# A change to a kernel

A Trainium2 kernel in raw Bass. Each change is traced through the code before it is run; then its result is given, and at the end why.

## The inputs

From the reference program:

~~~python
D_MODEL = 1024
BATCH = 1
SEQ = 1024
DEPTH = 1
D_MIX = 2 * D_MODEL
D_SSM = D_MIX // 2
SSM_HEAD_DIM = 64
SSM_HEADS = D_SSM // SSM_HEAD_DIM
SSM_GROUPS = 2
SSM_HEADS_PER_GROUP = SSM_HEADS // SSM_GROUPS
D_STATE = 128
D_CONV = 5
CHUNK = 128
D_XBC = D_SSM + 2 * SSM_GROUPS * D_STATE
D_ATTN = D_MIX - D_SSM
ATTN_HEADS = 8
ATTN_HEAD_DIM = D_ATTN // ATTN_HEADS // 2
ATTN_V_DIM = 2 * ATTN_HEAD_DIM
Q_BLOCK = 128
D_IN_PROJ = D_SSM + D_XBC + 2 * SSM_HEADS + 4 * D_ATTN
ALPHA = (2.0 * DEPTH) ** 0.25
BETA = (8.0 * DEPTH) ** -0.25
LN_EPS = 1e-5
RMS_EPS = 1e-5
_first_inputs = first_inputs
_narrow_inputs = first_inputs
CHUNK_2 = 64
D_MIX_2 = D_MODEL
HEAD_DIM = 64
GROUP_W = D_MIX_2 // 4
A_GROUPS = GROUP_W // HEAD_DIM
A_BLOCK = 128
B_HEADS = GROUP_W // HEAD_DIM
B_PREV_CHUNKS = 8
B_BAND = (B_PREV_CHUNKS + 1) * CHUNK_2
REL_CLIP = 128
C_HEADS = GROUP_W // HEAD_DIM
IDX_HEADS = 8
IDX_DIM = 64
TOPK_MAX = 256
T5_BUCKETS = 32
T5_MAX_DIST = 128
N_MEM = 256
def setup_inputs(seed=0):
    out = dict(first_inputs(seed))
    for name, value in second_inputs(seed + 1).items():
        if name != "x":
            out[name + "_2"] = value
    for name, value in third_inputs(seed + 2).items():
        if name != "x":
            out[name + "_3"] = value
    return out
def setup_inputs(seed=0):
    import zlib
    import numpy as np
    out = dict(_drawn_inputs(seed))
    spreads = {}
    factors = {'sinks_3': 2.82, 'norm_mlp_g_3': 2.714}
    for name, (base, spread) in spreads.items():
        noise = np.random.default_rng([zlib.crc32(name.encode()), seed]).standard_normal(out[name].shape)
        drawn = base * np.exp(spread * noise) if base else spread * noise
        out[name] = __import__('jax').numpy.asarray(drawn.astype(out[name].dtype))
    for name, factor in factors.items():
        out[name] = (out[name] * factor).astype(out[name].dtype)
    return out
~~~

## The kernel

This version passes the check below. Parts that the changes do not touch are left out, as marked.

~~~python
import math
from contextlib import ExitStack
import concourse.bass as bass
from concourse import mybir
P = 128
D = 1024
S = 1024
ST = S // P
KT = D // P
F32 = mybir.dt.float32
F32R = mybir.dt.float32r
ALU = mybir.AluOpType
# ... lines 13 to 37 left out
def shape_constants(np):
    eye = np.eye(P, dtype=np.float32)
# ... lines 40 to 57 left out
S_LEN = S
# ... lines 59 to 76 left out
    def at(self, name, n):
        return self[name], n + (TAKEN_OVER[name][1] if name in TAKEN_OVER else 0)
# ... lines 79 to 85 left out
    def __init__(self, S, name, lanes, order=()):
        self.sems, self.values, self.n = [S[f"{name}{i}"] for i in range(lanes)], [0] * lanes, 0
        self.order = list(order)
        self.at = {x: (self.sems[i % lanes], 16 * (i // lanes + 1)) for i, x in enumerate(self.order)}
    def start(self, e, name, out, in_):
        lane = self.n % len(self.sems)
        if self.values[lane]:
            e.wait_ge(self.sems[lane], self.values[lane])
        e.dma_start(out, in_).then_inc(self.sems[lane], 16)
        self.n, self.values[lane] = self.n + 1, self.values[lane] + 16
        if self.order:
            assert self.order[self.n - 1] == name, (self.order[self.n - 1], name)
        self.at[name] = (self.sems[lane], self.values[lane])
    def __getitem__(self, name):
        return self.at[name]
class Space:
    def __init__(self, nc, prefix, start, end):
        self.nc, self.prefix, self.at, self.end = nc, prefix, start, end
    def take(self, name, shape, dtype=F32):
        n = 4
        for k in shape[1:]:
            n *= k
        t = self.nc.alloc_sbuf_tensor_at(f"{self.prefix}_{name}", shape, dtype, offset=self.at)
        self.at += (n + 31) // 32 * 32
        assert self.at <= self.end, (self.prefix, name, self.at, self.end)
        return t[tuple(slice(None) for _ in shape)]
    def several(self, name, count, shape, dtype=F32):
        return [self.take(f"{name}{i}", shape, dtype) for i in range(count)]
# ... lines 114 to 124 left out
def columns(w, c0, n):
    return w[:, c0:c0 + n].rearrange("(k p) n -> p k n", p=P)
def products(pe, out, pairs):
    for i, (lhsT, rhs) in enumerate(pairs):
        last = pe.matmul(out, lhsT, rhs, start=i == 0, stop=i == len(pairs) - 1)
    return last
def natural(pe, out, xT, st, w, c0, n, more=()):
    return products(pe, out, [(xT[:, k, st * P:(st + 1) * P], w[:, k, c0:c0 + n]) for k in range(KT)] + list(more))
def flipped(pe, out, xT, s0, n, w, c0, m):
    return products(pe, out, [(w[:, k, c0:c0 + m], xT[:, k, s0:s0 + n]) for k in range(KT)])
def flipped_pair(pe, pair, xT, w, c0, m=P):
    for half in range(2):
        last = flipped(pe, pair[0:m, half * 512:(half + 1) * 512], xT, half * 512, 512, w, c0, m)
    return last
def transposed(pe, bank, blocks, eye):
    for i, b in enumerate(blocks):
        n = b.shape[0]
        last = pe.transpose(bank[:, i * P:i * P + n], b, eye[0:n, 0:n])
    return last
def parts_products(pe, out, pairs):
    n, i = 3 * len(pairs), 0
    for lhsT, rhs in pairs:
        for x, y in ((lhsT[0], rhs[0]), (lhsT[0], rhs[1]), (lhsT[1], rhs[0])):
            last = pe.matmul(out, x, y, start=i == 0, stop=i == n - 1)
            i += 1
    return last
# ... lines 151 to 179 left out
    sp, S, L, dr, m = K.sp, K.S, K.loads, K.dr, K.p1
# ... lines 181 to 191 left out
    for st in range(1, 3):
# ... lines 193 to 198 left out
    for st in range(3, ST):
# ... lines 200 to 208 left out
    a, S, m = K.a, K.S, K.p1
# ... lines 210 to 214 left out
    v, S, m = K.v, K.S, K.p1
    v.wait_ge(S["nw_hi"], item + 1)
    v.tensor_tensor(m.wlo[item % 4], m.stage[item % 2], m.whi[item % 4], ALU.subtract).then_inc(S["nw_lo"], 1)
def dve_norm(K):
    v, S, m = K.v, K.S, K.p1
# ... lines 220 to 225 left out
    def turned_lo(st):
        v.wait_ge(S["ln_hi"], st + 1)
        cols = slice(st * P, (st + 1) * P)
# ... lines 229 to 238 left out
    for st in range(ST):
# ... lines 240 to 258 left out
        w, st = n // ST, n % ST
        if st in (2, 4) and w + 1 < len(NAT) and 2 * (w + 1) + (st == 4) >= 4:
# ... lines 261 to 264 left out
    a, S, m = K.a, K.S, K.p1
# ... lines 266 to 273 left out
    for st in range(ST):
        a.wait_ge(S["ln_turned"], st + 1)
        a.activation(K.hThi[:, :, st * P:(st + 1) * P], by_k(K.pair[3]), ACT.Copy).then_inc(S["ln_hi"], 1)
        if st in (1, 2):
# ... lines 278 to 281 left out
        w, st = n // ST, n % ST
# ... lines 283 to 287 left out
def pe_norm(K):
    pe, S, m = K.pe, K.S, K.p1
    pe.wait_ge(*K.loads["eye"])
    def job(n):
        w, st = n // ST, n % ST
# ... lines 293 to 298 left out
        cols = slice(st * P, (st + 1) * P)
# ... lines 300 to 304 left out
    for st in range(ST):
# ... lines 306 to 316 left out
    g, S, m = K.g, K.S, K.p1
    g.wait_ge(S["half"], 1)
    def saved(n):
        w, half = NAT[n // ST]
# ... lines 321 to 324 left out
    for st in range(ST):
# ... lines 326 to 340 left out
    for st in range(ST - 3, ST):
# ... lines 342 to 368 left out
def item_quarter(K, n, pair, q):
    half, ks = q // 2, range(4 * (q % 2), 4 * (q % 2) + 4)
    ss = slice(half * 512, (half + 1) * 512)
# ... lines 372 to 379 left out
    sp, S, L, dr, m = K.sp, K.S, K.loads, K.dr, K.p2
# ... lines 381 to 398 left out
    pe, S, m = K.pe, K.S, K.p2
# ... lines 400 to 443 left out
    a, S, m = K.a, K.S, K.p2
# ... lines 445 to 495 left out
def dve_conv(K):
    v, S, vs, m = K.v, K.S, K.vs, K.p2
# ... lines 498 to 504 left out
    for raw in m.raw:
# ... lines 506 to 531 left out
    for r in range(12):
# ... lines 533 to 544 left out
        raw, acc = m.raw[r % 2], m.acc[r % 3]
# ... lines 546 to 568 left out
    g, S, m = K.g, K.S, K.p2
# ... lines 570 to 587 left out
        at = []
# ... lines 589 to 597 left out
    pe, S = K.pe, K.S
# ... lines 599 to 606 left out
        last = item_quarter(K, n, K.pair[0], q)
# ... lines 608 to 610 left out
    a, S, qk = K.a, K.S, K.p3.qk
# ... lines 612 to 620 left out
def dve_quarters(K, ks):
    v, S = K.v, K.S
    for k in ks:
        x = k // 2
        if k % 2:
# ... lines 626 to 628 left out
            hi, lo = K.p3.qk[x % 3]
# ... lines 630 to 635 left out
def sp_scan(K):
    sp, S, L, m = K.sp, K.S, K.loads, K.p3
# ... lines 638 to 658 left out
    def parts(x):
        cols = slice(x % 2 * 512, (x % 2 + 1) * 512)
        sp.wait_ge(S["qk_lo"], x + 1)
        for part in range(2):
# ... lines 663 to 685 left out
    pe, S, m = K.pe, K.S, K.p3
# ... lines 687 to 689 left out
        last = pe.matmul(K.pair[3][:, k * P:(k + 1) * P], m.y[c % 2][:, k * P:(k + 1) * P], m.diag[k // 4], start=True, stop=True)
    last.then_inc(S["sc_m"], 1)
def pe_scan(K):
    pe, S, m = K.pe, K.S, K.p3
# ... lines 694 to 731 left out
        for half in range(2):
# ... lines 733 to 779 left out
    a, S, m = K.a, K.S, K.p3
# ... lines 781 to 784 left out
        for part, (table, mask) in enumerate(((K.dtA_hi, K.upper), (K.dtA_lo, K.upper), (K.dtA_hi, K.lower))):
# ... lines 786 to 835 left out
    g, S, m = K.g, K.S, K.p3
# ... lines 837 to 888 left out
    v, S, lq = K.v, K.S, K.p4.lq
# ... lines 890 to 900 left out
    v, S, vs, m = K.v, K.S, K.vs, K.p3
# ... lines 902 to 938 left out
        half = slice(gr * 512, (gr + 1) * 512)
# ... lines 940 to 1017 left out
    S = K.S
# ... lines 1019 to 1022 left out
    for part in range(2):
        e.wait_ge(*K.loads[("qk_out", HALVES - 1, part)])
UNITS = A_HEADS * ST
def sp_att(K):
    sp, S, L, dr, m = K.sp, K.S, K.loads, K.dr, K.p4
# ... lines 1028 to 1045 left out
        for part in range(2):
# ... lines 1047 to 1049 left out
    for half in range(2):
        cols = slice(half * 512, (half + 1) * 512)
# ... lines 1052 to 1060 left out
def pe_att(K):
    pe, S, m = K.pe, K.S, K.p4
    pe.wait_ge(S["sc_exp"], 2 * ST)
    for r in range(UNITS + 5):
        if r < UNITS:
# ... lines 1066 to 1073 left out
            for i in range(2):
# ... lines 1075 to 1078 left out
                for half in range(2):
                    cols = slice(half * 512, (half + 1) * 512)
# ... lines 1081 to 1110 left out
    a, S, m = K.a, K.S, K.p4
# ... lines 1112 to 1139 left out
    v, S, vs, m = K.v, K.S, K.vs, K.p4
# ... lines 1141 to 1188 left out
    g, S, m = K.g, K.S, K.p4
# ... lines 1190 to 1202 left out
    S = K.S
    e.wait_ge(S["att_y"], UNITS)
    e.wait_ge(S["att_yc"], UNITS)
    for half in range(14, 16):
# ... lines 1207 to 1209 left out
    sp, S, L, m = K.sp, K.S, K.loads, K.p5
# ... lines 1211 to 1218 left out
        for st in range(4 * sh, 4 * sh + 4):
# ... lines 1220 to 1222 left out
    a, S, m = K.a, K.S, K.p5
# ... lines 1224 to 1239 left out
        last = a.activation(m.whi[g % 2], m.wstage[g % 2], ACT.Copy)
# ... lines 1241 to 1244 left out
    v, S, m = K.v, K.S, K.p5
# ... lines 1246 to 1255 left out
        last = v.tensor_tensor(m.wlo[g % 2], m.wstage[g % 2], m.whi[g % 2], ALU.subtract)
# ... lines 1257 to 1260 left out
    sp, S, L, m = K.sp, K.S, K.loads, K.p5
# ... lines 1262 to 1264 left out
    for st in range(4):
# ... lines 1266 to 1271 left out
    for st in range(4, ST):
# ... lines 1273 to 1279 left out
    pe, S, m = K.pe, K.S, K.p5
# ... lines 1281 to 1299 left out
    for n, kind in TAIL1:
# ... lines 1301 to 1318 left out
    a, S, m = K.a, K.S, K.p5
# ... lines 1320 to 1324 left out
    for n, kind in TAIL1:
# ... lines 1326 to 1340 left out
    g, S, m = K.g, K.S, K.p5
    att_over(K, g)
    for st in range(ST):
# ... lines 1344 to 1349 left out
def dve_out1(K):
    v, S, vs, m = K.v, K.S, K.vs, K.p5
# ... lines 1352 to 1355 left out
        v.scalar_tensor_tensor(r, r, ALPHA, K.pair[st % 4], ALU.mult, ALU.add).then_inc(S["pj_res"], 1)
    def first(st):
# ... lines 1358 to 1367 left out
    def second(st):
# ... lines 1369 to 1396 left out
    def low(st):
        cols = slice(st * P, (st + 1) * P)
        v.wait_ge(S["pj_hT"], st + 1)
        v.tensor_tensor(K.h2lo[:, :, cols], by_k(turn_pair(K, st)), K.h2hi[:, :, cols], ALU.subtract).then_inc(S["pj_hlo"], 1)
# ... lines 1401 to 1403 left out
    for st in range(4, ST):
        residual(st)
    for st in range(4):
# ... lines 1407 to 1423 left out
def project_one_over(K, e):
    e.wait_ge(K.S["pj_hT"], ST)
    e.wait_ge(K.S["pj_hlo"], ST)
    e.wait_ge(K.S["pj_h2"], ST)
    for st in range(4, ST):
        e.wait_ge(*K.stores[("b1p", st)])
K_ORDER = (0, 1, 2, 3, 6, 7, 4, 5)
EARLY_K = 6
# ... lines 1432 to 1436 left out
def act_part_y(K, q, out):
    a, S, o = K.a, K.S, K.project["b2p"]
    src, hi, _ = part_y(K, q, out)
    if q == 0 and not out:
        a.wait_ge(S["at_sc"], ALL_UNITS)
    if q >= 2:
        a.wait_ge(S["pj_mm"], o.n0 + 2 * q - 2)
    if out:
        a.wait_ge(S["at_gate"], A_UNITS // 2 + 2 * (q + 1))
    else:
        for i in range(2):
            a.wait_ge(*K.loads[("b2p", "y", q, i)])
    a.activation(hi, src, ACT.Copy).then_inc(S["py_hi"], 1)
def dve_part_y(K, q, out):
    v, S = K.v, K.S
    src, hi, lo = part_y(K, q, out)
    v.wait_ge(*S.at("py_hi", 2 * q + out + 1))
    v.tensor_tensor(lo, src, hi, ALU.subtract).then_inc(S["py_lo"], 1)
def act_part_w(K, c):
    a, S, o = K.a, K.S, K.project["b2p"]
    ks = slice(K_ORDER[2 * c], K_ORDER[2 * c] + 2)
    for half in range(2):
        if c == 0:
            a.wait_ge(*K.loads[("b2p", "w", half)])
        a.activation(o.whi[half][:, ks], o.w[half][:, ks], ACT.Copy).then_inc(S["pw_hi"], 1)
def dve_part_w(K, c):
    v, S, o = K.v, K.S, K.project["b2p"]
    ks = slice(K_ORDER[2 * c], K_ORDER[2 * c] + 2)
    for half in range(2):
        v.wait_ge(*S.at("pw_hi", 2 * c + half + 1))
        v.tensor_tensor(o.wlo[half][:, ks], o.w[half][:, ks], o.whi[half][:, ks], ALU.subtract).then_inc(S["pw_lo"], 1)
def sp_quarter(K, q):
    o = K.project["b2p"]
    cols = slice(q * 2 * P, (q + 1) * 2 * P)
    for i, (k0, k1) in enumerate(((0, 4), (6, 8))):
# ... lines 1472 to 1474 left out
        K.loads.start(K.sp, ("b2p", "y", q, i), o.y[q][:, 4 * i:4 * i + k1 - k0], o.yT_dram[k0:k1, :, cols].rearrange("k p s -> p k s"))
def sp_project(K, p):
    sp, S, L, o = K.sp, K.S, K.loads, K.project[p]
    attend_over(K, sp)
    for q in (2, 3):
# ... lines 1480 to 1485 stand in the diff
        L.start(sp, (p, "h", st), o.h[st % 2], o.h_dram[st * P:(st + 1) * P, :])
    sp.wait_ge(S["pj_mm"], o.n0 + ST)
    for name, tile, src in o.ahead:
        L.start(sp, name, tile, src)
def pe_project(K, p):
    pe, S, o = K.pe, K.S, K.project[p]
    for r in range(ST + 2):
        st = r - 2
        if st >= 0:
            if st == 0:
                pe.wait_ge(S["at_gate"], ALL_UNITS // 4)
            if st >= 2:
# ... lines 1498 to 1503 stand in the diff
                pe.wait_ge(S["pj_res"], o.n0 + r - 1)
            elif r == 0:
                pe.wait_ge(S["at_shift"], ALL_UNITS)
            for c in range(KT // 2):
# ... lines 1508 to 1511 left out
                for half in range(2):
                    for j in (2 * c, 2 * c + 1):
                        hi = o.yhi[q % 2][:, j, cols]
                        lo = o.out_lo[:, j - EARLY_K, r * P:(r + 1) * P] if out else o.ylo[q][:, j, cols]
# ... lines 1516 to 1519 left out
def dve_project(K, p):
    v, S, vs, o = K.v, K.S, K.vs, K.project[p]
# ... lines 1522 to 1524 left out
    for r in range(ST + 1):
# ... lines 1526 to 1528 left out
        st = r - 1
        if st >= 0:
# ... lines 1531 to 1535 left out
            v.wait_ge(S["pj_std"], o.n0 + st + 1)
            norm_scale(K, v, s, x, x, o.g, o.b).then_inc(S["pj_r"], 1)
            v.wait_ge(S["pj_r"], o.n0 + st + 1)
            h2, s = o.h2[st % 2], K.stat[(2 * st + 1) % 12]
            if st >= 2:
                v.wait_ge(S["pj_turned"], o.n0 + st - 1)
# ... lines 1542 to 1544 left out
            if o.b2 is not None:
# ... lines 1546 to 1548 left out
                v.wait_ge(S["pj_std2"], o.n0 + st + 1)
                norm_scale(K, v, s, h2, x, o.g2, o.b2).then_inc(S["pj_h2"], 1)
            else:
                square_stats(K, v, s, h2, x, RMS3_EPS).then_inc(S["pj_var2"], 1)
                v.wait_ge(S["pj_std2"], o.n0 + st + 1)
                square_scale(K, v, s, h2, x, o.g2).then_inc(S["pj_h2"], 1)
        if r < ST:
# ... lines 1556 to 1558 left out
            v.wait_ge(S["pj_mm"], o.n0 + r + 1)
            v.wait_ge(*K.loads[(p, "h", r)])
            v.scalar_tensor_tensor(x, o.h[r % 2], ALPHA, K.pair[r % 2], ALU.mult, ALU.add).then_inc(S["pj_res"], 1)
            v.wait_ge(S["pj_res"], o.n0 + r + 1)
# ... lines 1563 to 1567 left out
def act_project(K, p):
    a, S, o = K.a, K.S, K.project[p]
# ... lines 1570 to 1572 left out
    for r in range(ST + 2):
# ... lines 1574 to 1576 left out
        st = r - 2
        if st >= 0:
            a.wait_ge(S["pj_turned"], o.n0 + st + 1)
            a.activation(o.hT[:, :, st * P:(st + 1) * P], by_k(K.pair[2 + st % 2]), ACT.Copy).then_inc(S["pj_hT"], 1)
        st = r - 1
        if 0 <= st < ST:
            a.wait_ge(S["pj_var"], o.n0 + st + 1)
            root(a, K.stat[(2 * st) % 12][:, 14:15]).then_inc(S["pj_std"], 1)
            a.wait_ge(S["pj_var2"], o.n0 + st + 1)
            s = K.stat[(2 * st + 1) % 12]
            root(a, s[:, 14:15] if o.b2 is not None else s[:, 1:2]).then_inc(S["pj_std2"], 1)
def pool_project(K, p):
    g, S, o = K.g, K.S, K.project[p]
    for st in range(ST):
        g.wait_ge(S["pj_h2"], o.n0 + st + 1)
        K.stores.start(g, (p, st), o.next_dram[st * P:(st + 1) * P, :], o.h2[st % 2] if o.b2 is not None else o.r[st % 3])
def project_over(K, e, p):
    o = K.project[p]
    e.wait_ge(K.S["pj_hT"], o.n0 + ST)
    e.wait_ge(K.S["pj_h2"], o.n0 + ST)
    e.wait_ge(K.S["pj_mm"], o.n0 + ST)
    for st in range(4, ST):
        e.wait_ge(*K.stores[(p, st)])
# ... lines 1600 to 1609 left out
    sp, S, L, dr, m = K.sp, K.S, K.loads, K.dr, K.p1
# ... lines 1611 to 1616 left out
    pe, S = K.pe, K.S
# ... lines 1618 to 1626 left out
    a, S = K.a, K.S
# ... lines 1628 to 1631 left out
    sp, S, L = K.sp, K.S, K.loads
# ... lines 1633 to 1641 left out
    sp, S, L, m = K.sp, K.S, K.loads, K.p2
# ... lines 1643 to 1645 left out
    pe, S, m = K.pe, K.S, K.p2
# ... lines 1647 to 1658 left out
        last = natural(pe, K.bank[7][:, i * 256:(i + 1) * 256], m.memT, i, m.wkv, 256, 256)
    last.then_inc(S["mem_mm"], 1)
def act_memory(K, i):
    a, S, m = K.a, K.S, K.p2
# ... lines 1663 to 1669 left out
    v, S, m = K.v, K.S, K.p2
# ... lines 1671 to 1673 left out
    sp, S, L, m = K.sp, K.S, K.loads, K.p2
    sp.wait_ge(S["mem_lo"], 1)
    sp.wait_ge(S["mem_out"], 3)
    for part in range(2):
# ... lines 1678 to 1680 left out
    for part in range(2):
# ... lines 1682 to 1708 left out
        for at, event in list(due):
# ... lines 1710 to 1712 left out
        n, half = HALVES2[q[1]]
# ... lines 1714 to 1734 left out
    kind, i = ITEMS2[m]
    if kind in ("ik", "iq"):
        for to in range(2):
            e.wait_ge(*K.stores[("stack", m, was, to)])
    elif kind in ("u", "z"):
# ... lines 1740 to 1754 left out
    kind, i = ITEMS2[n]
# ... lines 1756 to 1770 left out
def dve_item2(K, n):
# ... lines 1772 to 1774 left out
    hi, lo = (w[:, :, 0:m] for w in weights2(K, n))
# ... lines 1776 to 1780 left out
def pool_item2(K, n):
    g, m = K.g, K.t2
    w = rows_of(n)
    hi, lo = (x[:, :, 0:w] for x in weights2(K, n))
# ... lines 1785 to 1791 left out
    n, half = HALVES2[x]
# ... lines 1793 to 1796 left out
    at, out = 0, {}
# ... lines 1798 to 1805 left out
def pe_half_quarter(K, x, part):
    pe, S, m = K.pe, K.S, K.t2
    n, half = HALVES2[x]
    hi, lo = weights2(K, n)
    w = rows_of(n)
    ss = slice(half * 512, (half + 1) * 512)
# ... lines 1812 to 1826 left out
def act_half(K, x):
    a, S = K.a, K.S
    n, half = HALVES2[x]
    kind, i = ITEMS2[n]
    w, bank = rows_of(n), K.bank[x % 2]
    ss = slice(half * 512, (half + 1) * 512)
# ... lines 1833 to 1839 left out
    a.activation(row2(K, n, 0, kind in PARTED)[0:w, ss], bank[0:w], func, bias=bias).then_inc(S["p1_act"], 1)
    for item in SPLIT_AFTER.get(x, ()):
        act_item2(K, item)
def dve_half(K, x):
    v, S = K.v, K.S
    n, half = HALVES2[x]
    kind, i = ITEMS2[n]
    if kind in PARTED:
        w = rows_of(n)
        ss = slice(half * 512, (half + 1) * 512)
# ... lines 1850 to 1860 left out
    sp, S, L, dr, m = K.sp, K.S, K.loads, K.dr, K.t2
# ... lines 1862 to 1883 left out
    pe, S, m = K.pe, K.S, K.t2
# ... lines 1885 to 1887 left out
        for part in range(2):
# ... lines 1889 to 1929 left out
    a, S, m = K.a, K.S, K.t2
# ... lines 1931 to 1942 left out
        elif event[0] in ("iw", "t"):
# ... lines 1944 to 1954 left out
    v, S, vs, m = K.v, K.S, K.vs, K.t2
    v.wait_ge(S["p1_read"], misc2(K, ("t", "v", 1)) + 1)
    for st in range(ST):
# ... lines 1958 to 1967 left out
    for st in range(ST):
# ... lines 1969 to 1975 left out
        self.K, self.steps = K, self.run()
# ... lines 1977 to 1979 left out
        K = self.K
        v, S, vs = K.v, K.S, K.vs
# ... lines 1982 to 2004 left out
    v, S, vs, m = K.v, K.S, K.vs, K.t2
# ... lines 2006 to 2053 left out
    g, S, m = K.g, K.S, K.t2
# ... lines 2055 to 2057 left out
        for part in range(2):
# ... lines 2059 to 2069 left out
    g, S, m = K.g, K.S, K.t2
# ... lines 2071 to 2114 left out
        for part in ([1] if kind in ("bv", "dv") else range(PASSED[kind])):
# ... lines 2116 to 2237 left out
def dve_attend(K, top):
# ... lines 2239 to 2245 left out
    for r in range(ALL_UNITS + 6):
# ... lines 2247 to 2281 left out
        if u >= 0 and u % 4 == 3:
# ... lines 2283 to 2289 left out
            cols = slice(t * P, (t + 1) * P)
# ... lines 2291 to 2293 left out
            v.tensor_tensor(C.outT[:, :, cols], K.bank[4 + u // 4 % 2][:, 0:256].rearrange("p (a s) -> p a s", a=2), A.gate[:, :, cols], ALU.mult).then_inc(S["at_gate"], 1)
# ... lines 2295 to 2342 left out
HV = KT // 2
PAD3 = CONV3 - 1
def tap_steps(K):
    v, S, vs, m = K.v, K.S, K.vs, K.m3
    for i in range(4):
        v.wait_ge(S["g3_gated"], i + 1)
# ... lines 2349 to 2362 left out
def sp_gate(K):
# ... lines 2364 to 2374 left out
    L.start(sp, "w_qk", K.slot[2], columns(K.w3, 0, 512))
    sp.wait_ge(S["g3_mm"], 7)
    L.start(sp, "w_v3", K.slot[0][:, :, 0:256], columns(K.w3, 512, 256))
    sp.wait_ge(S["g3_mm"], 8)
# ... lines 2379 to 2395 stand in the diff
        for h in (2 * i, 2 * i + 1):
            if h == 0:
                pe.wait_ge(*K.loads["hot3"])
                pe.wait_ge(*K.loads["tab3"])
            if h >= 4:
                pe.wait_ge(S["win_copied"], h - 3)
            products(pe, K.bank[4 + h % 4][:, 0:WIN_LEN], [(m.tab[:, h:h + 1].to_broadcast([32, P]), m.hot)]).then_inc(S["win_mm"], 1)
def act_gate(K):
    a, S, m = K.a, K.S, K.m3
    project_over(K, a, "b2p")
    for i in range(4):
        a.wait_ge(S["g3_mm"], 2 * i + 1)
        if i:
            a.wait_ge(S["g3_gated"], i)
        a.activation(m.sig, K.pair[0], ACT.Sigmoid).then_inc(S["g3_sig"], 1)
        for h in (2 * i, 2 * i + 1):
# ... lines 2412 to 2414 left out
            a.activation(m.row, K.bank[4 + h % 4][:, 0:WIN_LEN], ACT.Copy).then_inc(S["win_copied"], 1)
def pool_gate(K):
# ... lines 2417 to 2420 left out
    for h in range(NH):
        scratch = K.win_dram[h]
        g.wait_ge(S["win_copied"], h + 1)
# ... lines 2424 to 2426 left out
def dve_gate(K, taps):
# ... lines 2428 to 2431 left out
    for i in range(4):
        v.wait_ge(S["g3_mm"], 2 * i + 2)
        v.wait_ge(S["g3_sig"], i + 1)
        v.tensor_tensor(m.pad[i][:, PAD3:], K.pair[1], m.sig, ALU.mult).then_inc(S["g3_gated"], 1)
# ... lines 2436 to 2444 left out
    v.tensor_tensor(m.bias, m.bias, over(m.win, 1, NH), ALU.add).then_inc(S["g3_small"], 1)
def pe_qkv3(K):
# ... lines 2447 to 2464 stand in the diff
    a, S, m = K.a, K.S, K.m3
    a.wait_ge(S["q3_edge"], 2)
    for r in range(ST + 2):
        st = r - 2
        if st >= 0:
            a.wait_ge(S["q3_turned"], st + 1)
            cols = slice(st * P, (st + 1) * P)
            for g in range(NKV):
                rr = slice(g * HD, (g + 1) * HD)
                a.activation(m.qT[rr, :, g, cols], K.pair[2 + st % 2][rr, 0:512].rearrange("p (i s) -> p i s", i=4), ACT.Copy)
            a.activation(m.kT[:, cols], K.pair[2 + st % 2][:, 512:640], ACT.Copy).then_inc(S["q3_out"], 1)
        if r < ST:
            pair, s = K.pair[r % 2], K.stat[r]
# ... lines 2478 to 2488 stand in the diff
    v, S, vs, m = K.v, K.S, K.vs, K.m3
# ... lines 2490 to 2493 left out
    for st in range(ST):
        raw, sq, s = m.raw[st % 2], m.sq[st % 3], K.stat[st]
        v.wait_ge(S["q3_sq"], st + 1)
        then(v.tensor_reduce(s[:, 0:10], by_head(sq), mybir.AxisListType.X, ALU.add))
# ... lines 2498 to 2503 stand in the diff
        v.tensor_tensor(by_head(sq[:, 512:640]), by_head(raw)[:, NH:10], m.gqk[:, NH:10], ALU.mult).then_inc(S["q3_scaled"], 1)
# ... lines 2505 to 2517 left out
def pe_mix(K, st):
# ... lines 2519 to 2521 left out
    transposed(pe, K.bank[6 + n % 2], [m.ys[(2 * st + 1) % 3][:, k * P:(k + 1) * P] for k in range(HV)], K.eye).then_inc(S["wn_turned"], 1)
def pe_window(K):
# ... lines 2524 to 2526 left out
    for r in range(N + 3):
# ... lines 2528 to 2531 left out
        if i is not None:
            if i == 0:
                pe.wait_ge(S["taps"], 4)
            else:
                pe.wait_ge(*S.at("n3_copied", i))
            transposed(pe, K.bank[3], [m.acc[k][:, i * P:(i + 1) * P] for k in range(4)], K.eye).then_inc(S["n3_turned"], 1)
        u = r - 3
        if 0 <= u < N:
# ... lines 2540 to 2543 left out
            products(pe, K.bank[4 + st % 2][:, h * HD:(h + 1) * HD],
                     [(m.turned[u % 4][:, k], m.vv[:, t0 + k, (h // 4) * HD:(h // 4 + 1) * HD]) for k in range(n)]).then_inc(S["wn_av"], 1)
        u = r - 2
        if 0 <= u < N:
# ... lines 2548 to 2552 left out
            transposed(pe, K.bank[6 + bank % 2], [m.maps[u % 4][:, k * P:(k + 1) * P] for k in range(n)], K.eye).then_inc(S["wn_turned"], 1)
# ... lines 2554 to 2570 left out
def act_out_weights(K, r):
    place = out_weights(K, r, K.a)
    if place:
# ... lines 2574 to 2576 left out
        K.a.activation(K.m4.whi[half][:, ks], K.slot[1 + half][:, ks], ACT.Copy).then_inc(K.S["o3_whi"], 1)
def dve_out_weights(K, r):
    place = out_weights(K, r, K.v)
    if place:
        c, half, ks = place
        K.v.wait_ge(*K.S.at("o3_whi", c + 1))
        K.v.tensor_tensor(K.m4.wlo[half][:, ks], K.slot[1 + half][:, ks], K.m4.whi[half][:, ks], ALU.subtract).then_inc(K.S["o3_wlo"], 1)
# ... lines 2584 to 2588 left out
def dve_parts(K, st):
    m, mixT = K.m4, K.m3.mixT
    K.v.wait_ge(*K.S.at("n3_mix", 2 * st + 1))
    K.v.tensor_tensor(mix_lo(K, st)[:, 0:HV], mixT[:, 0:HV, st * P:(st + 1) * P], m.mhi[st % 2][:, 0:HV], ALU.subtract).then_inc(K.S["n3_mlo"], 1)
def act_window(K):
    a, S, m = K.a, K.S, K.m3
    N = ST * NH
    for r in range(N + 2):
# ... lines 2597 to 2617 left out
        if i is not None:
            a.wait_ge(*S.at("n3_turned", i + 1))
            a.activation(K.m3n.y[:, i], K.bank[3], ACT.Copy).then_inc(S["n3_copied"], 1)
# ... lines 2621 to 2624 left out
def power(K, x):
    return K.g.tensor_tensor(x, x, K.half.to_broadcast([P, x.shape[1]]), ALU.pow)
def pool_window(K):
    g, S = K.g, K.S
    for r in range(ST * NH):
        u = r - 4
        if u >= 0 and u % NH == NH - 1:
            st = u // NH
            g.wait_ge(*S.at("wn_ms", st + 1))
            power(K, K.stat[(2 * st + 1) % 12][:, 1:2]).then_inc(S["wn_root"], 1)
        i = norm3_tile(r, 3)
        if i is not None:
            g.wait_ge(*S.at("n3_ms", i + 1))
            power(K, K.m3n.rs0[:, i:i + 1]).then_inc(S["n3_root"], 1)
def window_scaled(K, st):
# ... lines 2640 to 2642 left out
    v.scalar_tensor_tensor(z, y, K.stat[(2 * st + 1) % 12][:, 1:2], m.ga, ALU.mult, ALU.mult).then_inc(S["wn_z"], 1)
# ... lines 2644 to 2653 left out
def dve_window(K, taps):
# ... lines 2655 to 2661 left out
    for r in range(N + 1):
# ... lines 2663 to 2666 left out
        if u < N:
# ... lines 2668 to 2674 left out
            if h == NH - 1:
                v.wait_ge(*S.at("wn_exp", u + 1))
                v.tensor_tensor(s[:, 0:NH], s[:, 0:NH], m.neg_sink, ALU.subtract).then_inc(S["wn_sink"], 1)
# ... lines 2678 to 2686 left out
        if i is not None:
            v.wait_ge(*S.at("n3_copied", i + 1))
# ... lines 2689 to 2702 left out
def sp_out3(K):
    sp, S, L, n, m = K.sp, K.S, K.loads, K.m3n, K.m4
# ... lines 2705 to 2709 left out
    L.start(sp, "gm", m.gm, rows(K.dr["norm_mlp_g_3"][0]))
    sp.wait_ge(*S.at("wn_copied", ST * NH + ST))
# ... lines 2712 to 2719 stand in the diff
        if st < 2:
            pe.wait_ge(*S.at("wn_copied", ST * NH + ST - 1 + st))
# ... lines 2722 to 2724 left out
        transposed(pe, K.bank[6 + st % 2], [n.z[st % 3][:, k * P:(k + 1) * P] for k in range(HV)], K.eye).then_inc(S["n3_turned"], 1)
    def part(r, conv):
        hi, lo, first = m.mhi[r % 2], mix_lo(K, r), HV if conv else 0
        pe.wait_ge(*S.at("n3_mlo", 2 * r + conv + 1))
        for half in range(2):
            for k in range(first, first + HV):
                for i, (x, w) in enumerate(((hi, m.whi), (hi, m.wlo), (lo, m.whi))):
                    last = pe.matmul(K.pair[r % 2][:, half * 512:(half + 1) * 512], x[:, k], w[half][:, k], start=k + i == 0, stop=k + i == KT + 1)
        return last
    pe.wait_ge(*S.at("o3_wlo", 8))
# ... lines 2735 to 2757 stand in the diff
        a.wait_ge(*S.at("n3_y", st + 1))
        a.activation(n.y[:, st], n.y[:, st], ACT.Silu).then_inc(S["n3_silu"], 1)
# ... lines 2760 to 2763 left out
        silu(st)
    mixed(0)
# ... lines 2766 to 2778 stand in the diff
def pool_out3(K):
    g, S, n = K.g, K.S, K.m3n
    for st in range(3):
        g.wait_ge(*S.at("n3_ms", ST + st + 1))
        power(K, n.rs[:, st:st + 1]).then_inc(S["n3_root"], 1)
# ... lines 2784 to 2797 stand in the diff
        vs.mark(instruction)
        v.wait_ge(vs.sem, vs.n)
# ... lines 2800 to 2807 left out
    def mixed(st):
# ... lines 2809 to 2811 left out
        v.tensor_tensor(mix_lo(K, st)[:, HV:KT], by_k(K.bank[6 + st % 2]), m.mhi[st % 2][:, HV:KT], ALU.subtract).then_inc(S["n3_mlo"], 1)
# ... lines 2813 to 2823 left out
    v.wait_ge(*S.at("wn_z", ST))
    squares(1)
# ... lines 2826 to 2843 stand in the diff
            if st >= 2:
                v.wait_ge(*S.at("o3_turned", st - 1))
            v.wait_ge(*S.at("o3_x", st + 1))
# ... lines 2847 to 2857 stand in the diff
def mlp_pairs():
    return [(kind, fb, i) for kind, fb in ITEMS for i in range(FB if kind == "up" else ST)]
def mlp_emptied(K, use):
    n = K.mlp_uses.index(use)
    if n < 4:
        return K.S.at("o3_lo", ST)
    kind, fb, i = K.mlp_uses[n - 4]
    return K.S.at("ml_relu", FB * fb + i + 1) if kind == "up" else K.S.at("ml_acc", ST * fb + i + 1)
def item_source(K, n):
    kind, fb = ITEMS[n]
# ... lines 2868 to 2888 stand in the diff
                for half in range(2):
                    ss = slice(half * 512, (half + 1) * 512)
                    last = parts_products(pe, pair[:, ss], [((hi[:, k, cols], lo[:, k, cols]), (K.m4.hi[:, k, ss], K.m4.lo[:, k, ss])) for k in range(KT)])
                last.then_inc(S["ml_up"], 1)
        else:
            pe.wait_ge(*S.at("ml_alo", FB * (fb + 1)))
            for st in range(ST):
                pair, cols = K.pair[K.mlp_uses.index((kind, fb, st)) % 4], slice(st * P, (st + 1) * P)
                pe.wait_ge(*mlp_emptied(K, (kind, fb, st)))
                for half in range(2):
                    ss = slice(half * 512, (half + 1) * 512)
# ... lines 2900 to 2921 stand in the diff
            continue
        for f in range(FB):
            i = FB * fb + f
            pair = K.pair[K.mlp_uses.index((kind, fb, f)) % 4]
            a.wait_ge(*S.at("ml_up", i + 1))
# ... lines 2927 to 2933 left out
            if f == 0:
                weights_split(K, n + 1, True, False)
# ... lines 2936 to 2942 stand in the diff
                i = FB * fb + f
                tmp = m.tmp[i % 3]
# ... lines 2945 to 2947 left out
                v.tensor_tensor(m.act[fb % 3][1][:, f], tmp, m.act[fb % 3][0][:, f], ALU.subtract).then_inc(S["ml_alo"], 1)
                if f == 0:
                    weights_split(K, n + 1, False, True)
        else:
            for st in range(ST):
# ... lines 2953 to 2956 left out
                v.tensor_tensor(K.m4.x3[:, st], K.m4.x3[:, st], pair, ALU.add).then_inc(S["ml_acc"], 1)
# ... lines 2958 to 2965 left out
SLOT_BYTES = 4 * KT * 512
# ... lines 2967 to 3036 left out
def block_two_memory(nc, K):
# ... lines 3038 to 3068 left out
    def stage(kind, order, k0, last):
# ... lines 3070 to 3093 left out
    first = lambda t: max(0, t - 4)
# ... lines 3095 to 3121 left out
        o.ylo.append(Space(nc, "b2outq", at, TOP).take(f"ylo{q}", [P, EARLY_K, 2 * P], F32R))
    assert a.at + 4 * EARLY_K * 2 * P <= mid0 and c.at + 4 * EARLY_K * 2 * P <= TOP
# ... lines 3124 to 3130 stand in the diff
    m.mixT, m.acc = keep.take("mixT", [P, KT, S_LEN]), keep.several("acc", 4, [P, S_LEN])
    mid = K.area1 + HT_BYTES // 2
# ... lines 3133 to 3138 left out
    m.qT, m.kT, m.vv = a.take("q", [P, 4, NKV, S_LEN]), a.take("k", [P, S_LEN]), a.take("v", [P, ST, P])
    m.gqk, m.win = a.take("gqk", [P, 10, HD]), a.take("win", [P, WIN])
    m.neg_sink, m.bias, m.ga = a.take("sink", [P, NH]), a.take("bias", [P, NH, WIN]), a.take("ga", [P, W2])
# ... lines 3142 to 3147 stand in the diff
    out_at, acc_at = TOP - 2 * HT_BYTES, K.area1 + HT_BYTES
    o = K.m4 = Part()
    o.hi = Space(nc, "b3h4a", K.area1, acc_at).take("hi", [P, KT, S_LEN], F32R)
    b, a = Space(nc, "b3outw", acc_at, keep.at), Space(nc, "b3out", out_at, TOP)
    o.x3, o.lo = a.take("x3", [P, ST, D]), a.take("lo", [P, KT, S_LEN], F32R)
    o.gm = b.take("gm", [P, D])
    o.lo0 = Space(nc, "b3out0", b.at + 4 * D, keep.at).take("lo", [P, KT, P], F32R)
# ... lines 3155 to 3167 left out
    w, b = K.m5, Space(nc, "b3mlp0", K.area0, K.area1)
    w.act = [(b.take(f"acthi{i}", [P, FB, S_LEN], F32R), b.take(f"actlo{i}", [P, FB, S_LEN], F32R)) for i in range(2)]
    b = Space(nc, "b3mlp1", acc_at, keep.at)
    w.act.append((b.take("acthi2", [P, FB, S_LEN], F32R), b.take("actlo2", [P, FB, S_LEN], F32R)))
    w.tmp = Space(nc, "b3mlp", keep.at, out_at).several("relu", 3, [P, S_LEN])
    slots = Space(nc, "b3mlpw", K.area0 - 3 * SLOT_BYTES, K.area0)
# ... lines 3174 to 3179 stand in the diff
    for st in range(ST):
        order += [("h", st - 1)] * (st > 0) + [("nat", st - 3)] * (st >= 3)
# ... lines 3182 to 3185 left out
    order += store_order_two() + [("b2y", k) for k in (2, 3, 6, 7)] + [("b2p", st) for st in range(ST)]
# ... lines 3187 to 3286 left out
def column_layouts(np, arrays):
    def cols(a):
# ... lines 3289 to 3313 left out
~~~

## The check

Each version is built for the chip and then run in the instruction-level simulator with its race detector on. The run must end, and the outputs must be finite and agree with the reference within bounds. A version can fail by a data race, a semaphore race, a deadlock, NaN or inf, wrong values, a read of memory that it has not written, or a refusal by the build. The simulator fills memory that was never written with NaN and refuses most reads of bytes that still belong to an earlier tile.

## Change 1, to the kernel above

~~~diff
--- before.py
+++ after.py
@@ -1480,6 +1480,7 @@
         sp_quarter(K, q)
     for name, tile, vec in o.vectors:
         L.start(sp, (p, name), tile, rows(vec))
+    L.start(sp, "w_g0", K.m3.wg0, columns(K.w3, 1280, P))
     for st in range(ST):
         if st >= 2:
             sp.wait_ge(S["pj_res"], o.n0 + st - 1)
@@ -1498,6 +1499,10 @@
                 pe.wait_ge(S["pj_hT"], o.n0 + st - 1)
             pe.wait_ge(S["pj_h2"], o.n0 + st + 1)
             transposed(pe, K.pair[2 + st % 2], [o.h2[st % 2][:, k * P:(k + 1) * P] for k in range(KT)], K.eye).then_inc(S["pj_turned"], 1)
+        if r == ST:
+            pe.wait_ge(*K.loads["w_g0"])
+            pe.wait_ge(S["pj_hT"], o.n0 + ST // 2)
+            gate_first(K, 0)
         if r < ST:
             q, cols = r // 2, slice(r % 2 * P, (r % 2 + 1) * P)
             if r >= 2:
@@ -2379,17 +2384,22 @@
     L.start(sp, "w_out3_0", K.slot[1], columns(K.dr["w_out_3"][0], 0, 512))
     sp.wait_ge(S["q3_mm"], ST)
     L.start(sp, "w_out3_1", K.slot[2], columns(K.dr["w_out_3"][0], 512, 512))
+def gate_first(K, half):
+    return flipped(K.pe, K.bank[half], K.hT, half * 512, 512, K.m3.wg0, 0, P)
 def pe_gate(K):
     pe, S, m = K.pe, K.S, K.m3
-    project_over(K, pe, "b2p")
+    pe.wait_ge(S["pj_hT"], K.project["b2p"].n0 + ST)
     for i in range(4):
         if i == 0:
-            pe.wait_ge(*K.loads["w_g"])
+            gate_first(K, 1).then_inc(S["g3_mm"], 1)
         else:
+            if i == 1:
+                pe.wait_ge(*K.loads["w_g"])
             pe.wait_ge(S["g3_sig"], i)
-        flipped_pair(pe, K.pair[0], K.hT, K.slot[0], i * P).then_inc(S["g3_mm"], 1)
+            flipped_pair(pe, K.pair[0], K.hT, K.slot[0], i * P).then_inc(S["g3_mm"], 1)
         if i == 0:
             pe.wait_ge(*K.loads["w_u"])
+            pe.wait_ge(S["pj_res"], K.project["b2p"].n0 + ST)
         else:
             pe.wait_ge(S["g3_gated"], i)
         flipped_pair(pe, K.pair[1], K.hT, K.slot[1], i * P).then_inc(S["g3_mm"], 1)
@@ -2447,18 +2457,22 @@
     pe, S, m = K.pe, K.S, K.m3
     for name in ("w_qk", "w_v3"):
         pe.wait_ge(*K.loads[name])
-    pe.wait_ge(S["g3_gated"], 4)
-    pe.wait_ge(S["win_copied"], 8)
     for r in range(ST + 2):
         st = r - 2
         if st >= 0:
+            if st == 0:
+                pe.wait_ge(S["win_copied"], 8)
             if st >= 2:
                 pe.wait_ge(S["q3_out"], st - 1)
             pe.wait_ge(S["q3_scaled"], st + 1)
             transposed(pe, K.pair[2 + st % 2], [m.sq[st % 3][:, i * P:(i + 1) * P] for i in range(5)], K.eye).then_inc(S["q3_turned"], 1)
         if r < ST:
-            if r >= 2:
-                pe.wait_ge(S["q3_sq"], r - 1)
+            if r == 0:
+                pe.wait_ge(S["g3_sig"], 4)
+            elif r == 1:
+                pe.wait_ge(S["g3_gated"], 4)
+            else:
+                pe.wait_ge(S["q3_v"], r - 1)
             natural(pe, K.pair[r % 2][:, 0:512], K.hT, r, K.slot[2], 0, 512)
             natural(pe, K.pair[r % 2][:, 512:768], K.hT, r, K.slot[0], 0, 256).then_inc(S["q3_mm"], 1)
 def act_qkv3(K):
@@ -2478,11 +2492,11 @@
             a.wait_ge(S["q3_mm"], r + 1)
             if r >= 2:
                 a.wait_ge(S["q3_scaled"], r - 1)
-            a.activation(m.raw[r % 2], pair[:, 0:640], ACT.Copy)
-            a.activation(m.vv[:, r], pair[:, 640:768], ACT.Copy)
             if r >= 3:
                 a.wait_ge(S["q3_turned"], r - 2)
             a.activation(m.sq[r % 3], pair[:, 0:640], ACT.Square, scale=HD ** -0.5).then_inc(S["q3_sq"], 1)
+            a.activation(m.raw[r % 2], pair[:, 0:640], ACT.Copy).then_inc(S["q3_raw"], 1)
+            a.activation(m.vv[:, r], pair[:, 640:768], ACT.Copy).then_inc(S["q3_v"], 1)
             a.wait_ge(S["q3_ms"], r + 1)
             root(a, s[:, 0:10]).then_inc(S["q3_root"], 1)
 def dve_qkv3(K, taps):
@@ -2498,6 +2512,7 @@
         v.tensor_scalar(s[:, 0:10], s[:, 0:10], RMS3_EPS, None, ALU.add).then_inc(S["q3_ms"], 1)
         v.wait_ge(S["q3_root"], st + 1)
         then(v.reciprocal(s[:, 0:10], s[:, 0:10]))
+        v.wait_ge(S["q3_raw"], st + 1)
         then(v.tensor_tensor(by_head(raw), by_head(raw), over(s[:, 0:10], 2, HD), ALU.mult))
         vs.mark(v.tensor_tensor(sq[:, 0:512].rearrange("p (i a e) -> p a i e", a=NKV, e=HD), raw[:, 0:512].rearrange("p (a i e) -> p a i e", a=NKV, e=HD),
                                 m.gqk[:, 0:NH].rearrange("p (a i) e -> p a i e", a=NKV), ALU.mult))
@@ -2712,8 +2727,9 @@
     for st in range(ST):
         L.start(sp, ("x3", st), m.x3[:, st], K.x3_dram[st * P:(st + 1) * P, :])
     sp.wait_ge(*S.at("n3_z", ST))
-    for i in range(2):
-        L.start(sp, ("mlp", i), item_tiles(K.m5.stage[i], i), item_source(K, i))
+    L.start(sp, ("mlp", 0), item_tiles(mlp_place(K, 0)[0], 0), item_source(K, 0))
+    sp.wait_ge(*S.at("o3_mm", ST))
+    L.start(sp, ("mlp", 1), item_tiles(mlp_place(K, 1)[0], 1), item_source(K, 1))
 def pe_out3(K):
     pe, S, n, m = K.pe, K.S, K.m3n, K.m4
     def turned(st):
@@ -2735,23 +2751,24 @@
     part(0, 0)
     turned(0)
     pe_mix(K, ST - 1)
-    for r in range(ST + 2):
-        if r < ST:
-            if r >= 2:
-                pe.wait_ge(*S.at("o3_x", r - 1))
-            elif r == 1:
-                pe.wait_ge(*S.at("n3_copied", ST))
-            if r:
-                part(r, 0)
-            part(r, 1).then_inc(S["o3_mm"], 1)
+    for r in range(ST):
+        if r >= 2:
+            pe.wait_ge(*S.at("o3_x", r - 1))
+        elif r == 1:
+            pe.wait_ge(*S.at("n3_copied", ST))
+        if r:
+            part(r, 0)
+        part(r, 1).then_inc(S["o3_mm"], 1)
         if r + 1 < ST:
             turned(r + 1)
-        st = r - 2
-        if st >= 0:
-            if st:
-                pe.wait_ge(*S.at("o3_lo", st))
-            pe.wait_ge(*S.at("o3_h", st + 1))
-            transposed(pe, K.pair[2], [m.h[st % 2][:, k * P:(k + 1) * P] for k in range(KT)], K.eye).then_inc(S["o3_turned"], 1)
+        if r:
+            row_turned(K, r - 1)
+def row_turned(K, st):
+    pe, S, m = K.pe, K.S, K.m4
+    if st:
+        pe.wait_ge(*S.at("o3_lo", st))
+    pe.wait_ge(*S.at("o3_h", st + 1))
+    transposed(pe, K.pair[2], [m.h[st % 2][:, k * P:(k + 1) * P] for k in range(KT)], K.eye).then_inc(S["o3_turned"], 1)
 def act_out3(K):
     a, S, n, m = K.a, K.S, K.m3n, K.m4
     def silu(st):
@@ -2766,13 +2783,15 @@
     act_mix(K, ST - 1)
     for st in range(3, ST):
         silu(st)
-    for r in range(ST + 2):
+    for r in range(ST + 1):
         if r + 1 < ST:
             if r:
                 a.wait_ge(*S.at("o3_mm", r))
             act_parts(K, r + 1)
             mixed(r + 1)
-        st = r - 2
+        if r == ST - 2:
+            weights_split(K, 0, True, False)
+        st = r - 1
         if st >= 0:
             a.wait_ge(*S.at("o3_turned", st + 1))
             a.activation(m.hi[:, :, st * P:(st + 1) * P], by_k(K.pair[2]), ACT.Copy).then_inc(S["o3_hi"], 1)
@@ -2784,14 +2803,12 @@
         if st == 0:
             g.wait_ge(*S.at("wn_ms", ST))
             power(K, K.stat[(2 * ST - 1) % 12][:, 1:2]).then_inc(S["wn_root"], 1)
-    for r in range(ST + 1):
+    for r in range(ST):
         if r + 3 < ST:
             g.wait_ge(*S.at("n3_ms", ST + r + 4))
             power(K, n.rs[:, r + 3:r + 4]).then_inc(S["n3_root"], 1)
-        st = r - 1
-        if st >= 0:
-            g.wait_ge(*S.at("o3_ms", st + 1))
-            power(K, K.stat[st][:, 1:2]).then_inc(S["o3_root"], 1)
+        g.wait_ge(*S.at("o3_ms", r + 1))
+        power(K, K.stat[r][:, 1:2]).then_inc(S["o3_root"], 1)
 def dve_out3(K):
     v, S, vs, n, m = K.v, K.S, K.vs, K.m3n, K.m4
     def then(instruction):
@@ -2826,18 +2843,18 @@
     mixed(0)
     squares(2)
     finished(1)
-    for r in range(ST + 2):
+    for r in range(ST + 1):
+        if r + 1 < ST:
+            dve_parts(K, r + 1)
         squares(r + 3)
         finished(r + 2)
-        if r + 1 < ST:
-            dve_parts(K, r + 1)
         if r < ST:
             v.wait_ge(*K.loads[("x3", r)])
             v.wait_ge(*S.at("o3_mm", r + 1))
             v.tensor_tensor(m.x3[:, r], m.x3[:, r], K.pair[r % 2], ALU.add).then_inc(S["o3_x"], 1)
         mixed(r + 1)
-        st = r - 1
-        if 0 <= st < ST:
+        st = r
+        if st < ST:
             h, s = m.h[st % 2], K.stat[st]
             if st == 0:
                 v.wait_ge(*K.loads["gm"])
@@ -2847,11 +2864,13 @@
             square_stats(K, v, s, h, m.x3[:, st], RMS3_EPS).then_inc(S["o3_ms"], 1)
             v.wait_ge(*S.at("o3_root", st + 1))
             v.scalar_tensor_tensor(h, m.x3[:, st], s[:, 1:2], m.gm, ALU.mult, ALU.mult).then_inc(S["o3_h"], 1)
-        st = r - 2
+        st = r - 1
         if st >= 0:
             v.wait_ge(*S.at("o3_hi", st + 1))
             cols = slice(st * P, (st + 1) * P)
             v.tensor_tensor(m.lo[:, :, cols], by_k(K.pair[2]), m.hi[:, :, cols], ALU.subtract).then_inc(S["o3_lo"], 1)
+        if r == ST - 2:
+            weights_split(K, 0, False, True)
 FB = 2
 BLOCKS = DFF // (FB * P)
 ITEMS = [("up", 0)] + [x for f in range(1, BLOCKS) for x in (("up", f), ("down", f - 1))] + [("down", BLOCKS - 1)]
@@ -2868,21 +2887,43 @@
     if kind == "up":
         return K.dr["w_mlp_up_3"][0][:, fb * FB * P:(fb + 1) * FB * P].rearrange("(k p) n -> p k n", p=P)
     return K.dr["w_mlp_down_3"][0][fb * FB * P:(fb + 1) * FB * P, :].rearrange("(k p) n -> p k n", p=P)
+def mlp_place(K, n):
+    m = K.m5
+    if n == 0:
+        return m.stage[0], m.hi0, m.lo0
+    return m.raw1 if n == 1 else m.stage[n % 2], m.whi[n % 2], m.wlo[n % 2]
 def item_tiles(ap, n):
     return ap.rearrange("p (k n) -> p k n", k=KT if ITEMS[n][0] == "up" else FB)
 def sp_mlp(K):
     sp, S, L, m = K.sp, K.S, K.loads, K.m5
     for n in range(2, len(ITEMS)):
-        sp.wait_ge(*S.at("ml_wlo", n - 1))
-        L.start(sp, ("mlp", n), item_tiles(m.stage[n % 2], n), item_source(K, n))
+        if n < 4:
+            sp.wait_ge(*S.at("ml_up", FB))
+        else:
+            sp.wait_ge(*S.at("ml_wlo", n - 1))
+        L.start(sp, ("mlp", n), item_tiles(mlp_place(K, n)[0], n), item_source(K, n))
 def pe_mlp(K):
     pe, S, m = K.pe, K.S, K.m5
-    pe.wait_ge(*S.at("o3_lo", ST))
     for n, (kind, fb) in enumerate(ITEMS):
-        hi, lo = item_tiles(m.whi[n % 2], n), item_tiles(m.wlo[n % 2], n)
+        hi, lo = (item_tiles(w, n) for w in mlp_place(K, n)[1:])
         pe.wait_ge(*S.at("ml_wlo", n + 1))
         act_hi, act_lo = m.act[fb % 3]
-        if kind == "up":
+        if n == 0:
+            for half in range(2):
+                for f in range(FB):
+                    if half == 0:
+                        if f == 0:
+                            pe.wait_ge(*S.at("o3_lo", ST // 2))
+                        pe.wait_ge(*S.at("o3_x", ST - 1 + f))
+                    elif f == 0:
+                        pe.wait_ge(*S.at("o3_lo", ST))
+                    ss, cols = slice(half * 512, (half + 1) * 512), slice(f * P, (f + 1) * P)
+                    last = parts_products(pe, K.pair[f][:, ss], [((hi[:, k, cols], lo[:, k, cols]), (K.m4.hi[:, k, ss], K.m4.lo[:, k, ss])) for k in range(KT)])
+                    if half:
+                        last.then_inc(S["ml_up"], 1)
+                    elif f == 0:
+                        row_turned(K, ST - 1)
+        elif kind == "up":
             for f in range(FB):
                 pair, cols = K.pair[K.mlp_uses.index((kind, fb, f)) % 4], slice(f * P, (f + 1) * P)
                 pe.wait_ge(*mlp_emptied(K, (kind, fb, f)))
@@ -2900,22 +2941,24 @@
                     last = parts_products(pe, pair[:, ss], [((act_hi[:, k, cols], act_lo[:, k, cols]), (hi[:, k, ss], lo[:, k, ss])) for k in range(FB)])
                 last.then_inc(S["ml_down"], 1)
 def weights_split(K, n, hi, lo):
-    e, S, m = (K.a if hi else K.v), K.S, K.m5
+    e, S = (K.a if hi else K.v), K.S
     if n >= len(ITEMS):
         return
+    stage, high, low = mlp_place(K, n)
     if hi:
         e.wait_ge(*K.loads[("mlp", n)])
-        if n >= 2:
+        if n == 2:
+            e.wait_ge(*S.at("ml_wlo", 2))
+        elif n >= 3:
             kind, fb = ITEMS[n - 2]
             e.wait_ge(*S.at("ml_up" if kind == "up" else "ml_down", (FB if kind == "up" else ST) * (fb + 1)))
-        e.activation(m.whi[n % 2], m.stage[n % 2], ACT.Copy).then_inc(S["ml_whi"], 1)
+        e.activation(high, stage, ACT.Copy).then_inc(S["ml_whi"], 1)
     if lo:
         e.wait_ge(*S.at("ml_whi", n + 1))
-        e.tensor_tensor(m.wlo[n % 2], m.stage[n % 2], m.whi[n % 2], ALU.subtract).then_inc(S["ml_wlo"], 1)
+        e.tensor_tensor(low, stage, high, ALU.subtract).then_inc(S["ml_wlo"], 1)
 def act_mlp(K):
     a, S, m = K.a, K.S, K.m5
     a.wait_ge(*S.at("o3_lo", ST))
-    weights_split(K, 0, True, False)
     for n, (kind, fb) in enumerate(ITEMS):
         if kind == "down":
             weights_split(K, n + 1, True, False)
@@ -2936,7 +2979,6 @@
 def dve_mlp(K):
     v, S, m = K.v, K.S, K.m5
     v.wait_ge(*S.at("o3_lo", ST))
-    weights_split(K, 0, False, True)
     for n, (kind, fb) in enumerate(ITEMS):
         if kind == "up":
             for f in range(FB):
@@ -3124,7 +3166,7 @@
     o.out_lo = Space(nc, "b2outT", mid0 + 12 * 1024, ring0).take("low", [P, 2, S_LEN], F32R)
     K.x3_dram = o.next_dram = dram("b3in_spill", (S_LEN, D))
     o.vectors = [("bias", o.bias, K.dr["b_out_2"][0]), ("g", o.g, K.dr["ln_g_2"][0]), ("b", o.b, K.dr["ln_b_2"][0]), ("g2", o.g2, K.dr["norm_mix_g_3"][0])]
-    o.ahead = [("w_g", K.slot[0], columns(K.w3, 1280, 512)), ("w_u", K.slot[1], columns(K.w3, 768, 512))]
+    o.ahead = [("w_g", K.slot[0][:, :, P:512], columns(K.w3, 1280 + P, 512 - P)), ("w_u", K.slot[1], columns(K.w3, 768, 512))]
 def block_three_memory(nc, K):
     keep, m = Space(nc, "b3keep", K.area1, TOP), Part()
     K.m3 = m
@@ -3142,6 +3184,7 @@
     m.maps, m.turned = a.several("maps", 4, [P, WIN]), a.several("turned", 4, [P, 2, P])
     m.raw, m.sq = spare.several("raw", 2, [P, 640]), spare.several("sq", 3, [P, 640])
     m.row = spare.take("toe", [P, WIN_LEN])
+    m.wg0 = Space(nc, "b3wg", a.at - 4 * P * KT - 96, a.at).take("first", [P, KT, P])
     hot_at = a.at
     m.hot, m.tab = a.take("hot", [32, WIN_LEN]), a.take("tab", [32, NH])
     K.win_dram = [nc.dram_tensor(f"win{h}", (P, WIN_LEN), F32).ap() for h in range(NH)]
@@ -3174,6 +3217,9 @@
     w.stage = slots.several("stage", 2, [P, 2 * S_LEN])
     parts = slots.several("part", 4, [P, 2 * S_LEN], F32R)
     w.whi, w.wlo = parts[0::2], parts[1::2]
+    first = Space(nc, "b3mlpw", K.slots0, K.slots0 + SLOT_BYTES)
+    w.lo0, w.hi0 = first.several("first", 2, [P, 2 * S_LEN], F32R)
+    w.raw1 = Space(nc, "b3mlpw", K.slots0 + SLOT_BYTES, K.area0).take("second", [P, 2 * S_LEN])
     K.mlp_uses = mlp_pairs()
 def store_order():
     order = []
~~~

### Trace

**1. Hunks, in order.**
- `sp_project`: new load `w_g0` into `K.m3.wg0`.
- `pe_project`: at `r == ST`, `gate_first(K, 0)` writes `K.bank[0]`.
- `pe_gate`: the i=0 gate product is split, `project_over` is dropped for PE, and a `pj_res` wait is added.
- `pe_qkv3`/`act_qkv3`/`dve_qkv3`: waits moved; new semaphores `q3_raw`, `q3_v`; Square now precedes the copies.
- `sp_out3`: the item 1 load waits for `o3_mm` 8.
- `pe/act/pool/dve_out3`: turns, stats and lows run one round earlier; row 7's turn goes into `pe_mlp`; item 0 is split inside out3.
- MLP: `mlp_place`, with new tiles `hi0`, `lo0`, `raw1`.
- Memory: `w_g` shrinks to columns 128..511; `wg0` and the first tiles are placed.

**2. Does `gate_first(K, 0)` overwrite bank 0 too early?** Pair 0 (banks 0 and 1) last held row 6. At r=8, PE has just waited `pj_h2` for n0+7, which is row 6's second norm. DVE issues that in its round 7, after the residual of row 6 in round 6, and that norm depends on it. Row 7's residual reads pair 1. The moving columns 0..511 need rows 0..3 of hT, and the wait is `pj_hT` n0+4. Closed.

**3. Rest of the i=0 gate.** `gate_first(K, 1)` writes bank 1 after `pj_hT` n0+8, which covers columns 512..1023. It gives `g3_mm` 1. The pair 1 product waits for `pj_res` n0+8, the last reader of pair 1, then gives 2. For i=1..3 the `flipped_pair` into pair 0 sits in the `else`, so the counts stay 2i+1 and 2i+2, and SP's waits on 7 and 8 keep their meaning. `K.slot[0][:, :, P:512]` holds source columns from 1280+128, so column offset i*P with i≥1 selects the right block; `wg0` holds the first 128. Values match.

**4. Waits lost with `project_over` on PE.** `pj_h2` n0+8 was already awaited at r=9, and `pj_mm` is PE's own. The store waits protected SBUF reuse, and PE writes only PSUM. The window products write banks 4 to 7. Their former readers are the hT copies of rows 6 and 7, covered by `pj_hT` n0+8. Nothing is left open here.

**5. `wg0` bytes.** It takes 8*128*4 = 4096 bytes, from `a.at - 4192` to `a.at - 96`. `turned` is four tiles of 1024 bytes, so `wg0` overlaps the last 96 bytes of `maps` and all but the last 96 of `turned`. Those are written only in the window, after q3 products that follow `gate_first(K, 1)` on PE. Which block-two tiles lie there during the load is left out; the SP load follows `attend_over`. The printed lines show no overlap.

**6. q3 PSUM.** r=0 writes pair 0 after `g3_sig` 4, the last sigmoid read. r=1 writes pair 1 after `g3_gated` 4. At r=2 the wait is `q3_v` 1. ACT issues Square, raw copy and vv copy in that order, and the Trainium skill's PSUM page calls its queue strict FIFO, so the vv increment follows the other reads of pair 0. The first turn, at r=2, writes pair 2 after `win_copied` 8. A middle trip, r=5, waits `q3_v` 4, meaning row 3, the previous tenant of pair 1. Good.

**7. q3 SBUF.** raw[r%2] is still behind `q3_scaled` r-1. sq[r%3] at r=3 waits `q3_turned` 1, so row 0 has been read. DVE reduces sq after `q3_sq`, and waits `q3_raw` before its in-place use of raw. ACT issues the raw copy before waiting for `q3_ms`, so no cycle forms. vv of row 7 precedes `q3_out` 8 on ACT. Does `q3_mm` 1 now imply less for the spare tiles? ACT still waits `q3_edge` 2; its increment is left out.

**8. out3 rounds.** PE round r does part(r), turned(r+1), row_turned(r-1). At r=1, row 0's turn needs `o3_h` 1, which DVE gives in round 0. DVE round 0 needs `o3_mm` 1, then ACT's mixed(1), then PE's turned(1), all in PE round 0. At r=5, row_turned(4) needs `o3_lo` 4 and `o3_h` 5. DVE round 4 gives both after `o3_hi` 4, which ACT gives in round 4 after PE's round 4 turn. No cycle.
Pool round r needs `n3_ms` for row r+3, given by squares(r+3) before the stats of row r in the same DVE round. finished(r+2) uses a root from Pool round r-1, or from the preamble when r=0. Moving dve_parts earlier is safe for its reused buffer: act_parts(r+1) waits `o3_mm` r before `n3_mix`. h at row 7 waits `o3_turned` 6, given in PE round 6.

**9. Item 0 split.** ACT round 6 waits load `("mlp", 0)`, which waits `n3_z` 8. DVE issues finished(7) in round 5. DVE does the low part at the end of round 6; ACT's split precedes ACT's `o3_hi` 6, so `ml_whi` 1 is there.
PE item 0 waits `ml_wlo` 1, `o3_lo` 4, then `o3_x` 7 for pair 0. After the f=0 first half it runs row_turned(7), which needs `o3_lo` 7 and `o3_h` 8 from DVE round 7. DVE round 8 then waits `o3_hi` 8 from ACT round 8. f=1 waits `o3_x` 8 for pair 1. The second half waits `o3_lo` 8. `ml_up` rises twice, on f=0 and f=1 in order, after both halves of each.

**10. First MLP tiles.** SLOT_BYTES is 16384, and the tiles are 8192 bytes. The definition of `slots0` is left out; if it is `area0 - 3*SLOT_BYTES`, `lo0` is exactly `stage[0]`, `hi0` is `stage[1]` and `raw1` is `whi[0]`. The low subtraction then writes exactly over its own input, element for element. VectorE's second-half port order matters only for partial overlap in single-source modes; this is a two-input op.
Is `stage` reloaded too soon? n=2 and n=3 wait `ml_up` 2, after PE's last read of `lo0` and `hi0`. Is `raw1` overwritten? The n=2 high split waits `ml_wlo` 2, the last read of `raw1`. The n=1 load waits `o3_mm` 8, so the out weights are dead. The conditional in `mlp_place` covers only the first tuple member, so n=1 gets (raw1, whi[1], wlo[1]). At n=3 the wait on item 1's `ml_up` 4 protects `whi[1]` and `wlo[1]`. n≥4 is as before.

**11. Builder points.** The semaphore table, load lanes and any load order list are left out; only the stores show an order list, and no store was added. New tile names differ from the old ones under prefix `b3mlpw`.

**12. Forecast.** No fault follows from the printed lines. The riskiest access is `hi0`/`lo0` sharing slot 0 with the stages, closed by `sp.wait_ge(*S.at("ml_up", FB))`. Next comes `wg0`, whose earlier tenants are not visible. The forecast is a pass.

Verdict before the run: it passes the check (chance of passing: 77 in 100).

### Result

The version passed the check.

## Why change 1 passed

A near version deadlocked:

~~~text
DeadlockException: Deadlock detected!
simulate(): machine quiescent with 47 timeline(s) still parked — deadlock:
  core 0 I-14842: parked on SemWait { wait: SyncWait { sync_type: semaphore, id: 229, ant_name: Some("ln_hi"), wait_mode: sem_ge_imm, wait_value: Some(9), wait_reg: None }, receive_overhead_ns: 29 }
  core 0 I-1875: parked on SemWait { wait: SyncWait { sync_type: semaphore, id: 155, ant_name: Some("conv_raw"), wait_mode: sem_ge_imm, wait_value: Some(20), wait_reg: None }, receive_overhead_ns: 0 }
[cut]
~~~

From that version to this one:

~~~diff
--- before.py
+++ after.py
@@ -2804,12 +2804,10 @@
             g.wait_ge(*S.at("wn_ms", ST))
             power(K, K.stat[(2 * ST - 1) % 12][:, 1:2]).then_inc(S["wn_root"], 1)
-    for r in range(ST + 1):
+    for r in range(ST):
         if r + 3 < ST:
             g.wait_ge(*S.at("n3_ms", ST + r + 4))
             power(K, n.rs[:, r + 3:r + 4]).then_inc(S["n3_root"], 1)
-        st = r - 1
-        if st >= 0:
-            g.wait_ge(*S.at("o3_ms", st + 1))
-            power(K, K.stat[st][:, 1:2]).then_inc(S["o3_root"], 1)
+        g.wait_ge(*S.at("o3_ms", r + 1))
+        power(K, K.stat[r][:, 1:2]).then_inc(S["o3_root"], 1)
 def dve_out3(K):
     v, S, vs, n, m = K.v, K.S, K.vs, K.m3n, K.m4
~~~

DVE's out3 loop now does row r's stats in round r: `st = r`, then `v.wait_ge(*S.at("o3_root", st + 1))`. Pool must therefore give `o3_root` r+1 without needing anything from DVE round r+1.

In the passing version, Pool round r first waits `n3_ms` ST+r+4. `squares(r + 3)` gives that earlier in the same DVE round. It then runs `g.wait_ge(*S.at("o3_ms", r + 1))` and the power, so the chain closes.

The near version kept `st = r - 1` on Pool. `o3_root` 1 came in Pool round 1, behind `n3_ms` 13 (ST+1+4). DVE had issued `squares` only up to row 3, count 12. `squares(4)` belongs to DVE round 1, behind the wait for `o3_root` 1, so neither engine could move.

The original kernel had the same Pool lag, but DVE's stats also lagged (`st = r - 1`). There `squares(4)` came before row 0's stats.

The deciding rule comes from the code: each engine's waits stand in program order. The message reports 47 parked timelines but not this pair. `ln_hi` 9 exceeds the 8 increments of its own loop, so it is likely a name taken over through `TAKEN_OVER`. That table is left out, so `conv_raw` 20 cannot be assigned either.

On a chip. No chip run of this version is shown, and a pass in the simulator leaves that open.

The trace in hindsight. The forecast was right. Step 8 decided it: "Pool round r needs `n3_ms` for row r+3, given by squares(r+3) before the stats of row r in the same DVE round" closes the chain here because Pool gives `o3_root` r+1 in round r; the near version gave it in round r+1.

Step 8 is also false in one place: "DVE round 4 gives both after `o3_hi` 4". `o3_h` 5 is issued before that wait; only `o3_lo` 4 follows it. The no-cycle conclusion stands.

Step 5 (earlier tenants of `wg0`), step 7 (`q3_edge`), step 10 (`slots0`) and step 11 (semaphore table, lanes) rested on left-out lines. The pass settles them for the simulator's check only.

To carry over. When a loop's work is moved one round earlier on one engine, recheck every engine that answers it: the answer for round r must not stand behind a wait that only the asker's round r+1 can meet.
